# A change to a kernel

A Trainium2 kernel in raw Bass. Each change is traced through the code before it is run; then its result is given, and at the end why.

## The inputs

From the reference program:

~~~python
D_MODEL = 1024
BATCH = 1
SEQ = 256
DEPTH = 1
HEAD_DIM = 64
DSA_GROUPS = ((128, 1), (512, 4), (2048, 16))
DSA_HEADS_PER_GROUP = 4
DSA_HEADS = DSA_HEADS_PER_GROUP * len(DSA_GROUPS)
MOBA_HEADS = 8
MOBA_BLOCK = 256
MOBA_TOPK = 3
MOBA_Q_CHUNK = 64
D_FF = ((8 * D_MODEL // 3 + 127) // 128) * 128
DSA_WIDTH = DSA_HEADS * HEAD_DIM
MOBA_WIDTH = MOBA_HEADS * HEAD_DIM
DSA_OUT = DSA_HEADS_PER_GROUP * HEAD_DIM
IN_WIDTH = 3 * DSA_WIDTH + 3 * MOBA_WIDTH + 2 * D_MODEL
EPS = 1e-6
NEG = -1e30
f32 = jnp.float32
DEPTH_2 = 2
N_Q_A = 16
N_KV_A = 2
GROUP_A = N_Q_A // N_KV_A
WINDOW = 128
BLOCK = 128
N_H_B = 16
ROT_DIM = HEAD_DIM // 4
ROPE_THETA = 500000.0
D_FF_2 = -(-8 * D_MODEL // (3 * 256)) * 256
N_MIXERS = 2
N_A = (DEPTH_2 + 1) // 2
N_B = DEPTH_2 // 2
QKV_A = (N_Q_A + 2 * N_KV_A) * HEAD_DIM
QKV_B = 3 * N_H_B * HEAD_DIM
_drawn_inputs = setup_inputs
def setup_inputs(seed=0):
    out = dict(first_inputs(seed))
    for name, value in second_inputs(seed + 1).items():
        if name != "x":
            out[name + "_2"] = value
    return out
def setup_inputs(seed=0):
    import zlib
    import numpy as np
    out = dict(_drawn_inputs(seed))
    spreads = {}
    factors = {'norm_ffn1': 5.695,
     'norm_mix': 6.612,
     'norm_ffn2': 7.26,
     'norm_final': 2.768,
     'ada_b_2': 3.764,
     'norm1_g_2': 4.204,
     'q_norm_a_2': 8.0,
     'k_norm_a_2': 8.0,
     'sinks_a_2': 32.297,
     'norm2_g_2': 6.08}
    for name, (base, spread) in spreads.items():
        noise = np.random.default_rng([zlib.crc32(name.encode()), seed]).standard_normal(out[name].shape)
        drawn = base * np.exp(spread * noise) if base else spread * noise
        out[name] = __import__('jax').numpy.asarray(drawn.astype(out[name].dtype))
    for name, factor in factors.items():
        out[name] = (out[name] * factor).astype(out[name].dtype)
    return out
~~~

## The kernel

This version passes the check below. Parts that the changes do not touch are left out, as marked.

~~~python
from contextlib import ExitStack
import numpy as np
import concourse.bass as bass
from concourse import mybir
P = 128
S = 256
D = 1024
KD = D // P
FF = 2816
KF = FF // P
HD = 64
EPS = 1e-6
# ... lines 13 to 26 left out
TURNS = 3
# ... lines 28 to 62 left out
MIX3_OUTS = [(w, i) for i in range(KD) for w in ("k3", "v3", "q3")]
# ... lines 64 to 80 left out
LAST = {o: i for i, (o, k) in enumerate(TILES)}
# ... lines 82 to 105 left out
for _name, _n in (("g_ffn1", 8), ("g_mix", 8), ("g_ffn2", 8), ("g_fin", 8), ("n1", 16), ("n2", 16), ("adab", 96),
                  ("gq", 1), ("gqp", 1), ("gk", 1), ("gkp", 1), ("sink", 16)):
    VEC[_name] = (sum(n for _, n in VEC.values()), _n)
NVEC = sum(n for _, n in VEC.values())
CON = {}
for _name, _n in (("ident", P), ("ones", P), ("perm", P), ("tri", P), ("dmask", 3 * P), ("mask2", S), ("blk", 2),
                  ("invf", 1), ("dist", 4 * S)):
    CON[_name] = (sum(n for _, n in CON.values()), _n)
NCON = sum(n for _, n in CON.values())
def constants():
# ... lines 116 to 120 left out
    put("ident", i == j)
    put("ones", np.ones((P, P)))
# ... lines 123 to 128 left out
    put("tri", i > j)
# ... lines 130 to 177 left out
def two_blocks(nc: bass.Bass, x_in, stream, ada, con_in, c_in, pos_in, out):
    with ExitStack() as ctx:
        def sb(name, shape, dt=F32, scope=ctx):
            return scope.enter_context(nc.sbuf_tensor(name, shape, dt))
# ... lines 182 to 208 left out
        ps = ctx.enter_context(nc.psum_tensor("ps", [P, 8, 512], F32))
# ... lines 210 to 238 left out
        with ExitStack() as scope:
# ... lines 240 to 244 left out
            qt2 = sb("qt2", [P, TURNS, 4, S], F32, scope)
            s2 = sb("s2", [P, 4, 2, 2 + 3 * P], F32, scope)
            pT2 = sb("pT2", [P, 2, 2, 3 * P], F32, scope)
# ... lines 248 to 252 left out
            stk = sb("stk", [P, 32], F32, scope)
            nsink = sb("nsink", [P, 16], F32, scope)
            dgk = sb("dgk", [P, 2, S], F32, scope)
        with ExitStack() as scope:
            k3 = sb("k3", [P, 2, 2, S], F32, scope)
            q3 = sb("q3", [P, 2, 2, S], F32, scope)
            vt3 = sb("vt3", [P, 2, 2, S], F32, scope)
# ... lines 260 to 266 stand in the diff
        raw_in = [sem(f"raw_in{i}") for i in range(RAW)]
        first_in = [sem(f"first_in{i}") for i in range(2)]
        x_part = [sem(f"x_part{i}") for i in range(len(X_PARTS) - 1)]
        cond_in, pos_in_sem, ident_in, con_rest, stored = (sem(n) for n in ("cond_in", "pos_in", "ident_in", "con_rest", "stored"))
        hi_done, lo_done, gemm, ada_done = (sem(n) for n in ("hi_done", "lo_done", "gemm", "ada_done"))
        h_hi, h_lo, x_new, sq_done, ss_done = (sem(n) for n in ("h_hi", "h_lo", "x_new", "sq_done", "ss_done"))
        rs_sum, rs_var, rs_exp, rb_done, rf_exp, rf_done, rt_sum, rt_done, t_done = (
# ... lines 274 to 284 left out
        nsink_ok, sink2, s2_done, low2, exp2, norm2, t2_done, pT2_ok, pv2_done, o2_hi, o2_lo = (
            sem(n) for n in ("nsink_ok", "sink2", "s2_done", "low2", "exp2", "norm2", "t2_done", "pT2_ok", "pv2_done", "o2_hi", "o2_lo"))
        plain3, shifted3, vT3_done, v3_ok, z3_done, zm3, ln3, sp3, zr_hi, zr_lo, c3_done, d3, exp3, pv3_done, o3_hi, o3_lo, tri_ok = (
            sem(n) for n in ("plain3", "shifted3", "vT3_done", "v3_ok", "z3_done", "zm3", "ln3", "sp3", "zr_hi", "zr_lo", "c3_done", "d3", "exp3",
                             "pv3_done", "o3_hi", "o3_lo", "tri_ok"))
# ... lines 290 to 295 left out
        def k(name, i=0, n=None):
            n = CON[name][1] if n is None else n
            return con[:, CON[name][0] + i:CON[name][0] + i + n]
# ... lines 299 to 382 left out
        def _(e):
            at = [0]
            def tiles(upto, begin, operand):
                while at[0] < upto:
# ... lines 387 to 393 left out
                    if o[0] in PAIRED:
                        wh, wl = (ring(w, c, j * P, (j + 2) * P) for w in (whi, wlo))
                        for tt in range(2):
                            b, x_hi, x_lo = bank[:, tt * S:tt * S + S], r_hi[:, tt * P:tt * P + P], r_lo[:, tt * P:tt * P + P]
                            e.matmul(b, x_hi, wh, start=kt == 0 and tt == 0, stop=False, skip_group_check=True)
                            if j == 0 and tt == 0:
                                e.wait_ge(lo_done, c + 2)
                            e.matmul(b, x_hi, wl, start=False, stop=False, skip_group_check=True)
                            mm = e.matmul(b, x_lo, wh, start=False, stop=kt == KD - 1, skip_group_check=True)
                        at[0] = i + 2
                    else:
                        wh, wl = (ring(w, c, j * P, (j + 1) * P) for w in (whi, wlo))
                        shared = o[0] in ("wo2", "wo3") and o[1] % 2 == 1
                        e.matmul(bank, wh, r_hi, start=i == FIRST[o] and not shared, stop=False, skip_group_check=True)
                        e.matmul(bank, wh, r_lo, start=False, stop=False, skip_group_check=True)
                        if j == 0 or i == CH // 2 and c == 0:
                            e.wait_ge(lo_done, c + 2 if i else 1)
                        mm = e.matmul(bank, wl, r_hi, start=False, stop=i == LAST[o], skip_group_check=True)
                        at[0] = i + 1
                    if at[0] - 1 in MARKS:
                        mm.then_inc(gemm, 1)
# ... lines 415 to 425 left out
            def sums(s):
# ... lines 427 to 430 left out
                for i in range(n):
                    mm = e.matmul(bank[:, i * S:(i + 1) * S], k("ones"), ss[i][:], start=True, stop=True, skip_group_check=True)
                mm.then_inc(rs_sum, 1)
                e.wait_ge(rs_sum, s + 1)
            def root_columns():
                e.wait_ge(rb_done, 2)
                for tt in range(2):
                    mm = e.matmul(ps[:, 7, tt:tt + 1], Rb[:, tt * P:(tt + 1) * P], k("ident", 0, 1), start=True, stop=True, skip_group_check=True)
                mm.then_inc(rt_sum, 1)
# ... lines 440 to 485 left out
            def turn(dst, src, n):
                for j in range(n):
                    mm = e.transpose(dst[:, j * P:(j + 1) * P], src(j), k("ident"))
                return mm
            def times_values(pT, value, first, last):
                bank = ps[:, 7, :]
                for tt, cols in enumerate((slice(0, S), slice(P, S))):
                    for hh in range(2):
                        mm = e.matmul(bank[HD * hh:HD * hh + HD, cols], value(tt, hh), pT(hh)[:, S * tt:S + P * tt],
                                      start=first and tt == 0, stop=last and tt == 1, skip_group_check=True)
                return mm
            def mix1():
# ... lines 498 to 511 left out
                def upto(tick, tile=0):
                    tiles(c0 + tick * CH + tile, begin, operand)
                def scores(q, jp, hh):
                    half = slice(HD * hh, HD * hh + HD)
                    e.wait_ge(scaled1, SCALED1[("qa", 4 + jp)])
                    if q:
                        e.wait_ge(low1, 2 * q)
                    for tt in range(2):
                        for g in range(3):
                            i = 2 * g + jp
                            dst = ps[:, 3, g * P:(g + 1) * P] if tt == 0 else ps[:, 4 + g // 2, g % 2 * S:g % 2 * S + S]
                            mm = e.matmul(dst, q1[half, i, P * tt:P * tt + P], k1[half, i, 0:P + P * tt], start=True, stop=True,
                                          skip_group_check=True)
                    mm.then_inc(s1_done, 1)
                def pair_scores(p):
# ... lines 527 to 529 left out
                    for part in range(2):
                        for hh in range(2):
                            half = slice(HD * hh, HD * hh + HD)
                            mm = e.matmul(ps[:, 3 + hh, P * part:P + 2 * P * part], q1[half, i, P * part:P * part + P], k1[half, i, 0:P + P * part],
                                          start=True, stop=True, skip_group_check=True)
                    mm.then_inc(s1_done, 1)
                def keys_first(n, src):
                    if n:
                        e.wait_ge(pT1_ok, n)
                    turn(ps[:, 6, :], lambda j: src[:, j * P:(j + 1) * P], 3).then_inc(t1_done, 1)
                def outputs(no, i, turned, first, last):
                    e.wait_ge(pT1_ok, turned)
                    times_values(lambda hh: pT1[:, hh, :], lambda tt, hh: v1[:, tt, i * P + HD * hh:i * P + HD * hh + HD], first,
                                 last).then_inc(pv1_done, 1)
                def turns(jp, tick):
                    upto(tick)
# ... lines 546 to 549 left out
                    for g in range(3):
                        for hh in range(2):
                            u = 2 * g + hh
                            upto(tick + u // 4, u % 4 * 2)
                            if g and hh == 0:
                                outputs(3 * jp + g - 1, 2 * g - 2 + jp, 6 * jp + u, g == 1, False)
                            keys_first(6 * jp + u, sA[:, hh, g, :])
                    upto(tick + 1, 4)
                    outputs(3 * jp + 2, 4 + jp, 6 * jp + 6, False, True)
                upto(0, SUM_AT[1])
                sums(1)
                upto(5)
                root_columns()
                for q, (tick, jp, hh) in enumerate(SETS):
                    upto(tick)
                    scores(q, jp, hh)
                    if hh == 1:
                        turns(jp, tick + 3)
                for tick, p in PAIRS:
                    upto(tick)
                    pair_scores(p)
                    if p:
                        pair_turns(p - 1, upto, keys_first, outputs, tick, 3)
                pair_turns(3, upto, keys_first, outputs, 39, 6)
                upto(46)
            def pair_turns(p, upto, keys_first, outputs, tick, tile):
                upto(tick, tile)
# ... lines 577 to 579 left out
                for hh in range(2):
                    upto(tick, tile + 2 * hh)
                    keys_first(12 + 2 * p + hh, sA[:, hh, p % 2, :])
                upto(tick, tile + 4)
                outputs(6 + p, 6 + p, 12 + 2 * p + 2, True, True)
# ... lines 585 to 629 left out
            def mix2():
# ... lines 631 to 646 left out
                products = heads_product(3, o2hi, o2lo, o2_hi, o2_lo, free)
                def upto(tick, tile=0):
                    tiles(c0 + min(tick * CH + tile, 10 * CH), begin, operand)
                    if tick >= 10:
                        tiles(c0 + tick * CH + tile, *products)
                def turn_queries(n, w1, w2):
                    e.wait_ge(shifted2, 1 + 2 * n + 2 if n else 2)
                    if n == 2:
                        e.wait_ge(kT2_ok, 1)
                    elif n:
                        e.wait_ge(du2, n)
                    bank = ps[:, 2, :]
                    e.matmul(bank[:, 0:S], k("perm"), w1, start=True, stop=True, skip_group_check=True)
                    for tt in range(2):
                        mm = e.matmul(bank[:, S + 2 * tt:S + 2 * tt + 2], w2[:, tt * P:(tt + 1) * P], k("blk"), start=True, stop=True,
                                      skip_group_check=True)
                    mm.then_inc(x2_done, 1)
                def key_roots():
                    e.wait_ge(dgk_ok, 1)
                    e.wait_ge(du2, 2)
                    for hh in range(2):
                        mm = e.matmul(ps[HD * hh:HD * hh + HD, 2, 0:S], k("ones", 0, HD), dgk[:, hh, :], start=True, stop=True,
                                      skip_group_check=True)
                    mm.then_inc(kb2_done, 1)
                def scores(i):
                    e.wait_ge(f2, i + 2)
                    if i == 0:
                        e.wait_ge(kT2_ok, 1)
                        e.wait_ge(plain2, 5)
                    else:
                        e.wait_ge(low2, 4 * i)
                    for part in range(2):
                        for hh in range(2):
                            half = slice(HD * hh, HD * hh + HD)
# ... lines 681 to 695 stand in the diff
                        e.wait_ge(o2_lo, i)
                    else:
                        e.wait_ge(v2_ok, 1)
                    times_values(lambda hh: pT2[:, i % 2, hh, :], lambda tt, hh: v2[:, tt, HD * hh:HD * hh + HD], True, True).then_inc(pv2_done, 1)
                upto(0, SUM_AT[3])
                sums(3)
                upto(4)
                turn_queries(0, kt2[:, 1, :], kt2[:, 2, :])
                upto(4, 2)
                e.wait_ge(shifted2, 3)
# ... lines 706 to 728 stand in the diff
                operand = normed(5, S + 2)
                def begin(o, new):
                    n = MIX3_OUTS.index(o)
                    if new and n < 3:
                        e.wait_ge(x_new, 4 * KD + n + 1)
                    if new and n >= 5:
                        e.wait_ge(plain3, {5: 2, 6: 0, 7: 1}.get(n, n - 3) + 1)
                    return ps[:, mix3_bank(o), 0:S + 2]
                def free(m):
                    if m < 6:
                        e.wait_ge(plain3, 22 + m // 2)
                    else:
                        e.wait_ge(zm3, 16)
                products = heads_product(5, o3hi, o3lo, o3_hi, o3_lo, free)
                def upto(tick, tile=0):
                    tiles(c0 + min(tick * CH + tile, 24 * CH), begin, operand)
                    if tick >= 24:
# ... lines 746 to 754 stand in the diff
                    if i:
                        e.wait_ge(zm3, 2 * i)
                    for part in range(2):
                        for hh in range(2):
                            half = slice(HD * hh, HD * hh + HD)
                            mm = e.matmul(ps[:, 3 + hh, S * part:S + P * part], k3[half, b, 1, P * part:P * part + P], q3[half, b, 1, P * part:S],
                                          start=True, stop=True, skip_group_check=True)
                    mm.then_inc(z3_done, 1)
                def behind(i):
                    for hh in range(2):
                        n, c = 2 * (i % 2) + hh, ps[:, 5 + hh, :]
                        e.wait_ge(zr_lo, 2 * i + hh + 1)
                        if i == 0 and hh == 0:
                            e.wait_ge(tri_ok, 1)
                            e.wait_ge(plain3, 5)
# ... lines 770 to 797 stand in the diff
                mm = e.matmul(ps[:, 7, 0:S], Rb[:, 0:P], Rb[:], start=True, stop=True, skip_group_check=True)
            mm.then_inc(warmed, 1)
            ffn(0)
            down(0)
            mix1()
            up()
            wout()
# ... lines 805 to 813 left out
        def _(e):
            at = [1]
            def lo(upto):
                while at[0] < len(SEQ) and (SEQ[at[0]][0] == "a" or SEQ[at[0]][1] <= upto):
# ... lines 818 to 847 left out
            def rows_anew(s, part):
                e.wait_ge(rb_done, s + 1)
                a, b = part * KD // 2, (part + 1) * KD // 2
# ... lines 851 to 986 left out
            def rope_angles():
# ... lines 988 to 1003 left out
                for part in (c1, c2, c3):
                    then(e.scalar_tensor_tensor(b, c, -part, b, ALU.mult, ALU.add))
# ... lines 1006 to 1015 left out
            def mix1():
# ... lines 1017 to 1076 left out
                def heads_lo(n):
                    e.wait_ge(y1_hi, n + 1)
                    e.tensor_tensor(y1lo[:, n, :], ps[:, 7, 0:S], y1hi[:, n, :].bitcast(F32), ALU.subtract).then_inc(y1_lo, 1)
# ... lines 1080 to 1083 left out
                for t in range(46):
# ... lines 1085 to 1094 left out
                    for q, (tick, jp, hh) in enumerate(SETS):
# ... lines 1096 to 1099 left out
                        if hh and t == tick + 5:
                            heads_lo(jp)
                    for tick, p in PAIRS:
                        if t == tick + 3:
                            heads_lo(2 + p)
# ... lines 1105 to 1144 left out
            def mix2():
                c0 = C0["mix2"]
                e.tensor_scalar(nsink[:], v("sink", 0, 16), -1.0, None, ALU.mult).then_inc(nsink_ok, 1)
                def plain(o, dst, bias):
# ... lines 1149 to 1153 left out
                    e.tensor_tensor(dst, bank[:, 0:S], Rb[:], ALU.mult).then_inc(plain2, 1)
# ... lines 1155 to 1164 left out
                def key_roots():
                    e.wait_ge(r2_ok, 1)
                    for hh in range(2):
                        for tt in range(2):
                            g = e.tensor_scalar(dgk[:, hh, tt * P:(tt + 1) * P], k("ident"), stk[:, 2 * tt + hh:2 * tt + hh + 1], None, ALU.mult)
                    g.then_inc(dgk_ok, 1)
# ... lines 1171 to 1174 left out
                def softened(i):
# ... lines 1176 to 1179 left out
                    for hh in range(2):
                        for tt in range(2):
                            s = s2[:, b, hh, (1 if tt == 0 else 2 + P):(1 + P if tt == 0 else 2 + 3 * P)]
# ... lines 1183 to 1185 left out
                def normed(i):
# ... lines 1187 to 1190 left out
                    for hh in range(2):
                        e.wait_ge(v_step.sem, v_step.n - 1 + hh)
                        for tt in range(2):
                            s = s2[:, b, hh, (1 if tt == 0 else 2 + P):(1 + P if tt == 0 else 2 + 3 * P)]
                            t = e.tensor_scalar(s, s, mx2[:, b, hh, 4 + tt:5 + tt], None, ALU.mult)
                    t.then_inc(norm2, 1)
                def heads_lo(i):
                    e.wait_ge(o2_hi, i + 1)
                    e.tensor_tensor(o2lo[:, i, :], ps[:, 7, 0:S], o2hi[:, i, :].bitcast(F32), ALU.subtract).then_inc(o2_lo, 1)
                for t in range(1, 18):
# ... lines 1201 to 1215 left out
                    if t == 4:
                        roots(0, stk, None)
                        key_roots()
                    if 0 <= t - 7 < KD:
                        normed(t - 7)
                    if t - 10 in WO2_AT:
                        residuals(3, WO2_AT[t - 10], c0 + t + 3)
# ... lines 1223 to 1233 stand in the diff
                    if t == 12:
                        modulate(1)
                    if t == 14:
                        shift_lo(1)
                for ms in ((2, 3), (4, 5), (6, 7)):
                    residuals(3, ms, c0 + 20)
                lo(c0 + 21)
            def mix3():
                c0 = C0["mix3"]
                def plain(o):
# ... lines 1244 to 1249 left out
                    if i > 1:
                        if w[0] == "v":
                            e.wait_ge(vT3_done, i - 1)
# ... lines 1253 to 1256 left out
                    e.tensor_tensor((k3, q3, vt3)[j][:, b, 0, :], bank[:, 0:S], Rb[:], ALU.mult).then_inc(plain3, 1)
                def masked(i):
# ... lines 1259 to 1261 left out
                    for hh in range(2):
                        e.tensor_tensor(z3[:, 2 * (i % 2) + hh, 0, :], ps[:, 3 + hh, 0:3 * P], k("dmask"), ALU.add).then_inc(zm3, 1)
                def softplus(i):
                    for hh in range(2):
                        z = z3[:, 2 * (i % 2) + hh]
                        e.wait_ge(ln3, 2 * i + hh + 1)
                        e.scalar_tensor_tensor(z[:, 2, :], z[:, 0, :], 0.0, z[:, 1, :], ALU.max, ALU.add).then_inc(sp3, 1)
                    for hh in range(2):
                        z = z3[:, 2 * (i % 2) + hh]
                        v_step.mark(e.scalar_tensor_tensor(z[:, 3, :], z[:, 0, :], 0.0, z[:, 1, :], ALU.min, ALU.subtract))
                def low_part(i):
                    for hh in range(2):
                        n = 2 * (i % 2) + hh
                        e.wait_ge(zr_hi, 2 * i + hh + 1)
                        e.tensor_tensor(zr3[:, n, 1, :], z3[:, n, 2, :], zr3[:, n, 0, :].bitcast(F32), ALU.subtract).then_inc(zr_lo, 1)
                def logs(i):
                    for hh in range(2):
                        z = z3[:, 2 * (i % 2) + hh]
                        e.wait_ge(c3_done, 2 * i + hh + 1)
                        e.tensor_tensor(z[:, 1, :], z[:, 3, :], ps[:, 5 + hh, 0:3 * P], ALU.subtract).then_inc(d3, 1)
                def heads_lo(i):
                    e.wait_ge(o3_hi, i + 1)
                    e.tensor_tensor(o3lo[:, i, :], ps[:, 7, 0:S], o3hi[:, i, :].bitcast(F32), ALU.subtract).then_inc(o3_lo, 1)
                for t in range(1, 32):
                    i, phase = divmod(t - 1, 3)
# ... lines 1287 to 1289 left out
                    if t == 3:
                        for w in ("k3", "v3", "q3"):
                            plain((w, 0))
                    elif t > 3 and i < KD:
                        plain((("k3", "v3", "q3")[phase], i))
                    if t - 24 in WO2_AT:
                        residuals(5, WO2_AT[t - 24], c0 + t + 3)
                    if phase == 1 and 0 < i <= KD:
# ... lines 1298 to 1311 stand in the diff
                        shift_lo(3)
                for ms in ((2, 3), (4, 5), (6, 7)):
                    residuals(5, ms, c0 + 34)
                lo(c0 + 35)
            e.memset(Rb[:], 0.0).then_inc(zeroed, 1)
            v_step.mark(e.memset(shift[:], 0.0))
            e.wait_ge(x_part[0], 16)
# ... lines 1319 to 1338 left out
        def _(e):
            at = [1]
            def hi(upto):
                while at[0] < len(SEQ) and (SEQ[at[0]][0] == "a" or SEQ[at[0]][1] <= upto):
# ... lines 1343 to 1345 left out
                    if kind == "w":
# ... lines 1347 to 1349 left out
                        e.activation(ring(whi, n), raw[:, s % RAW, :], ACT.Copy).then_inc(hi_done, 1)
            def first_hi(i):
# ... lines 1352 to 1354 left out
                e.activation(ring(whi, 0)[:, a], raw[:, 0, a], ACT.Copy).then_inc(hi_done, 1)
            def exp_ln_table():
                e.add_instruction(mybir.InstLoadActFuncSet(name=nc.get_next_instruction_name(), act_func_set_id=EXP_LN_SET))
            def operand_hi(s, m):
# ... lines 1359 to 1362 left out
                e.activation(hhi[:, m, 0:S], x[:, m, :], ACT.Copy, scale=gain(s, m)).then_inc(h_hi, 1)
            def rows_hi(s, c, per, part):
                for m in range(part * KD // 2, (part + 1) * KD // 2):
# ... lines 1366 to 1368 left out
            def squares(s, m):
                for i in range(SQUARES[s]):
                    if m >= 3:
                        e.wait_ge(ss_done, sum_no(s, m - 2, i))
                    dst = ss[i][:] if m == 0 else sq[i][:, m % 2, :]
                    e.activation(dst, x[:, m, :], ACT.Square, scale=v("g_fin", m) if i else 1.0).then_inc(sq_done, 1)
# ... lines 1375 to 1391 left out
            def shift_hi(j):
# ... lines 1393 to 1395 left out
                e.activation(hhi[:, :, S:S + 2], shift[:, layer, half, :, :], ACT.Copy).then_inc(sh_hi, 1)
# ... lines 1397 to 1405 left out
            def hidden_hi(n, f):
                e.wait_ge(hid_f, n * KF + f + 1)
                e.activation(hidhi[:, f, :], hidf[:, f % 3, :], ACT.Copy).then_inc(hid_hi, 1)
# ... lines 1409 to 1452 left out
            def mix1():
                c0 = C0["mix1"]
                def values(i, o):
                    e.wait_ge(gemm, END[o])
                    if i == 0:
                        e.wait_ge(rt_done, 1)
                    bank = ps[:, mix1_bank(o), :]
                    for tt in range(2):
                        t = e.activation(v1[:, tt, i * P:(i + 2) * P], bank[:, tt * S:tt * S + S], ACT.Copy, scale=rtok[:, tt:tt + 1])
                    t.then_inc(valued1, 1)
                def exps(q, hh):
                    s, mx = sA[:, hh], st1[:, hh, :]
                    for tt in range(2):
                        e.wait_ge(low1, 2 * q + tt + 1)
                        e.activation(s[:, :, tokens(tt)], s[:, :, tokens(tt)], ACT.Exp, bias=mx[:, 4 + tt:5 + tt], scale=-1.0,
                                     accum_out=mx[:, 6 + tt:7 + tt]).then_inc(exp1, 1)
# ... lines 1469 to 1474 left out
                def turned(n):
                    e.wait_ge(t1_done, n + 1)
                    if n > 1:
                        e.wait_ge(pv1_done, n // 2)
                    e.activation(pT1[:, n % 2, :], ps[:, 6, 0:3 * P], ACT.Copy).then_inc(pT1_ok, 1)
                def heads_hi(n, product):
                    e.wait_ge(pv1_done, product)
                    e.activation(y1hi[:, n, :], ps[:, 7, 0:S], ACT.Copy).then_inc(y1_hi, 1)
                for t in range(46):
                    if t == 2:
                        estimate(1)
                    if t in (8, 10, 12):
                        values(t - 8, ("va", t - 8))
                    if t == 21:
                        values(6, ("vb", 0))
                    if t == 27:
                        values(8, ("vb", 2))
                    for q, (tick, jp, hh) in enumerate(SETS):
                        if hh and t == tick + 3:
                            for n in range(4):
                                turned(6 * jp + n)
                        if hh and t == tick + 4:
                            for n in range(4, 6):
                                turned(6 * jp + n)
                            heads_hi(jp, 3 * jp + 3)
                    hi(c0 + t + 4)
                    for q, (tick, jp, hh) in enumerate(SETS):
                        if t == tick:
                            exps(q, hh)
                    for tick, p in PAIRS:
                        if t == tick + 2:
                            turned(12 + 2 * p)
                            turned(12 + 2 * p + 1)
                    for tick, p in PAIRS:
                        if t == tick:
                            pair_exps(p)
                        if t == tick + 2:
                            heads_hi(2 + p, 6 + p + 1)
# ... lines 1513 to 1517 left out
            def up():
                c0 = C0["up"]
                def merged_hi(m):
                    e.wait_ge(mg_sum, m + 1)
                    e.activation(mghi[:, m, :], mg[:, m % 2, 0, :], ACT.Copy).then_inc(mg_hi, 1)
# ... lines 1523 to 1543 left out
            def mix2():
# ... lines 1545 to 1553 left out
                    e.wait_ge(a_step.sem, a_step.n)
                    e.activation(st[:, 8:12], st[:, 4:8], ACT.Exp, scale=-0.5).then_inc(exp2r, 1)
                def exps(i):
                    b = i % 4
                    for hh in range(2):
                        for tt in range(2):
                            e.wait_ge(low2, 4 * i + 2 * hh + tt + 1)
# ... lines 1561 to 1571 stand in the diff
                for t in range(1, 18):
                    if t == 2:
                        estimate(3)
                    if t == 12:
                        closing_estimate()
                    if t == 3:
                        shifted(1, kt2[:, 1, :], kt2[:, 2, :], kt2[:, 0, :], stk[:, 30:31])
                        shifted(2, vt2[:, 1, :], None, vt2[:, 0, :], stk[:, 31:32])
                    if 0 <= t - 3 < KD:
                        i = t - 3
                        if i >= TURNS:
                            e.wait_ge(f2, i - TURNS + 2)
                        shifted(i + 3, qt2[:, i % TURNS, 0, :], qt2[:, i % TURNS, 1, :], q2[:, i, :], st2[:, i, 30:31])
                    if t == 4:
                        estimate_roots(0, stk)
                        e.wait_ge(vT2_done, 1)
                        e.activation(v2[:], ps[:, 6, 0:S].rearrange("p (t f) -> p t f", t=2), ACT.Copy).then_inc(v2_ok, 1)
# ... lines 1589 to 1602 stand in the diff
                        operands(4, WO2_AT[t - 10])
                for ms in ((2, 3), (4, 5), (6, 7)):
                    operands(4, ms)
# ... lines 1606 to 1612 stand in the diff
                    e.wait_ge(plain3, MIX3_OUTS.index((w, i)) + 1)
                    e.activation(buf[:, b, 1, :], buf[:, b, 0, :], ACT.Identity, bias=st3[:, b, j:j + 1],
                                 scale=HD ** -0.5 if w[0] == "q" else 1.0).then_inc(shifted3, 1)
                def log_terms(i):
                    for hh in range(2):
                        z = z3[:, 2 * (i % 2) + hh]
                        e.wait_ge(zm3, 2 * i + hh + 1)
# ... lines 1620 to 1624 left out
                def high_part(i):
                    for hh in range(2):
                        n = 2 * (i % 2) + hh
                        e.wait_ge(sp3, 2 * i + hh + 1)
                        e.activation(zr3[:, n, 0, :], z3[:, n, 2, :], ACT.Copy).then_inc(zr_hi, 1)
                def exps(i):
                    for hh in range(2):
# ... lines 1632 to 1637 stand in the diff
                for t in range(1, 32):
                    i, phase = divmod(t - 1, 3)
                    if t == 2:
                        estimate(5)
                    if t == 3:
                        for w in ("k3", "v3", "q3"):
                            shifted(w, 0)
                    elif t > 3 and i < KD:
                        shifted(("k3", "v3", "q3")[phase], i)
                    if phase == 1:
# ... lines 1648 to 1663 stand in the diff
                        operands(6, WO2_AT[t - 24])
                for ms in ((2, 3), (4, 5), (6, 7)):
                    operands(6, ms)
                hi(c0 + 36)
            exp_ln_table()
            operand_hi(0, 0)
            first_hi(0)
# ... lines 1671 to 1697 left out
        def _(e):
# ... lines 1699 to 1723 left out
                    e.wait_ge(rope_ok, 1)
                e.tensor_tensor(w3, w1, rope[:, cos, :], ALU.mult).then_inc(cos2, 1)
            def rotated(n, w0, w3, w4):
                e.wait_ge(cos2, n + 1)
                e.wait_ge(du2, n + 1)
                e.tensor_tensor(w0, w3, w4, ALU.add).then_inc(f2, 1)
# ... lines 1730 to 1736 stand in the diff
                z.then_inc(sink2, 1)
            sums(0, range(1, KD))
            sums(1, range(1, KD))
            biases()
            sums(2, range(1, KD))
            sums(3, range(1, KD))
            for i in range(4):
# ... lines 1744 to 1746 left out
            for i in range(KD):
                w = qt2[:, i % TURNS]
# ... lines 1749 to 1757 left out
def layout(inputs):
# ... lines 1759 to 1771 left out
    w["q3"], w["k3"], w["v3"] = (a["wqkv_b_2"][0][:, i * D:(i + 1) * D] for i in range(3))
# ... lines 1773 to 1808 left out
~~~

## The check

Each version is built for the chip and then run in the instruction-level simulator with its race detector on. The run must end, and the outputs must be finite and agree with the reference within bounds. A version can fail by a data race, a semaphore race, a deadlock, NaN or inf, wrong values, a read of memory that it has not written, or a refusal by the build. The simulator fills memory that was never written with NaN and refuses most reads of bytes that still belong to an earlier tile.

## Change 1, to the kernel above

~~~diff
--- before.py
+++ after.py
@@ -260,7 +260,7 @@
             v3 = sb("v3", [P, 2, 2, P], F32, scope)
             z3 = sb("z3", [P, 4, 4, 3 * P], F32, scope)
             zr3 = sb("zr3", [P, 4, 2, 3 * P], F32R, scope)
-            trir = sb("trir", [P, P], F32R, scope)
+            trir = sb("trir", [P, 2, P], F32R, scope)
             o3hi = sb("o3hi", [P, KD, S], F32R, scope)
             o3lo = sb("o3lo", [P, KD, S], F32R, scope)
             st3 = sb("st3", [P, 2, 4], F32, scope)
@@ -681,15 +681,19 @@
                             mm = e.matmul(ps[:, 3 + hh, P * part:P + 2 * P * part], q2[half, i, P * part:P * part + P], kT2[half, 0:P + P * part],
                                           start=True, stop=True, skip_group_check=True)
                     mm.then_inc(s2_done, 1)
-                def keys_first(i, hh):
+                def keys_first(i):
                     e.wait_ge(norm2, i + 1)
-                    n = 2 * i + hh
-                    if n:
-                        e.wait_ge(pT2_ok, n)
+                    if i:
+                        e.wait_ge(pT2_ok, 2 * i)
                     else:
                         e.wait_ge(plain2, 6)
-                    s = s2[:, i % 4, hh, :]
-                    turn(ps[:, 6, :], lambda j: s[:, (1, 2 + P, 2 + 2 * P)[j]:(1, 2 + P, 2 + 2 * P)[j] + P], 3).then_inc(t2_done, 1)
+                    if i:
+                        e.wait_ge(o2_lo, i)
+                    for j in range(6):
+                        dst = ps[:, 6, j * P:(j + 1) * P] if j < 4 else ps[:, 7, (j - 2) * P:(j - 1) * P]
+                        o = (1, 2 + P, 2 + 2 * P)[j % 3]
+                        mm = e.transpose(dst, s2[:, i % 4, j // 3, o:o + P], k("ident"))
+                    mm.then_inc(t2_done, 1)
                 def outputs(i):
                     e.wait_ge(pT2_ok, 2 * i + 2)
                     if i:
@@ -706,23 +710,21 @@
                 turn(ps[:, 6, :], lambda j: vt2[:, 1, j * P:(j + 1) * P], 2).then_inc(vT2_done, 1)
                 upto(4, 6)
                 turn_queries(1, qt2[:, 0, 0, :], qt2[:, 0, 1, :])
-                for t in range(5, 16):
-                    if 0 <= t - 6 < KD:
-                        upto(t)
+                upto(5, 2)
+                key_roots()
+                upto(5, 4)
+                turn_queries(2, qt2[:, 1, 0, :], qt2[:, 1, 1, :])
+                for t in range(6, 16):
+                    upto(t, 1)
+                    if t - 6 < KD:
                         scores(t - 6)
-                    if t == 5:
-                        upto(t, 2)
-                        key_roots()
-                    if 0 <= t - 8 < KD:
-                        upto(t, 3)
+                    if t > 7:
                         outputs(t - 8)
-                    if 0 < t - 4 < KD:
-                        upto(t, 4)
+                    upto(t, 4)
+                    if t - 4 < KD:
                         turn_queries(t - 3, qt2[:, (t - 4) % TURNS, 0, :], qt2[:, (t - 4) % TURNS, 1, :])
-                    for hh in range(2):
-                        if 0 <= t - 7 < KD:
-                            upto(t, 5 + 2 * hh)
-                            keys_first(t - 7, hh)
+                    if 0 <= t - 7 < KD:
+                        keys_first(t - 7)
                 upto(18)
             def mix3():
                 c0 = C0["mix3"] * CH
@@ -746,9 +748,12 @@
                         tiles(c0 + tick * CH + tile, *products)
                 def turn_values(i):
                     e.wait_ge(shifted3, 3 * i + 2)
-                    if i > 1:
-                        e.wait_ge(o3_lo, i - 1)
-                    turn(ps[:, 7, :], lambda j: vt3[:, i % 2, 1, j * P:(j + 1) * P], 2).then_inc(vT3_done, 1)
+                    if i:
+                        e.wait_ge(zm3, 2 * i)
+                        e.wait_ge(v3_ok, i)
+                    for j in range(2):
+                        mm = e.transpose(ps[:, 3 + j, 3 * P:4 * P], vt3[:, i % 2, 1, j * P:(j + 1) * P], k("ident"))
+                    mm.then_inc(vT3_done, 1)
                 def scores(i):
                     b = i % 2
                     e.wait_ge(shifted3, 3 * i + 3)
@@ -770,28 +775,32 @@
                         if i:
                             e.wait_ge(d3, 2 * i - 1 + hh)
                         for part in range(2):
-                            e.matmul(c[:, 0:3 * P], trir[:], zr3[:, n, part, :], start=part == 0, stop=False, skip_group_check=True)
-                        e.matmul(c[:, P:S], k("ones"), z3[:, n, 2, S:3 * P], start=False, stop=True, skip_group_check=True).then_inc(c3_done, 1)
+                            e.matmul(c[:, 0:3 * P], trir[:, 0, :], zr3[:, n, part, :], start=part == 0, stop=False, skip_group_check=True)
+                        for part in range(2):
+                            mm = e.matmul(c[:, P:S], trir[:, 1, :], zr3[:, n, part, S:3 * P], start=False, stop=part == 1, skip_group_check=True)
+                        mm.then_inc(c3_done, 1)
                 def outputs(i):
                     e.wait_ge(exp3, 2 * i + 2)
-                    e.wait_ge(v3_ok, min(i + 2, KD))
+                    e.wait_ge(v3_ok, i + 1)
+                    if i:
+                        e.wait_ge(o3_lo, i)
                     times_values(lambda hh: z3[:, 2 * (i % 2) + hh, 1, :], lambda tt, hh: v3[:, i % 2, tt, HD * hh:HD * hh + HD], True,
                                  True).then_inc(pv3_done, 1)
                 upto(0, SUM_AT[5])
                 sums(5)
-                for i in range(KD + 2):
-                    if 0 < i <= KD:
-                        upto(3 * i + 1)
-                        scores(i - 1)
+                for i in range(1, KD + 1):
+                    upto(3 * i + 1)
+                    if i > 2:
+                        outputs(i - 3)
                     if i > 1:
-                        upto(3 * i + 2, 2)
-                        outputs(i - 2)
-                    if 0 < i <= KD:
-                        upto(3 * i + 3, 6)
-                        behind(i - 1)
-                    if i < KD:
-                        upto(3 * i + 3, 7)
-                        turn_values(i)
+                        behind(i - 2)
+                    turn_values(i - 1)
+                    scores(i - 1)
+                upto(27, 6)
+                outputs(KD - 2)
+                behind(KD - 1)
+                upto(29, 2)
+                outputs(KD - 1)
                 upto(32)
             e.wait_ge(zeroed, 1)
             for _ in range(WARM):
@@ -1223,11 +1232,11 @@
                     lo(c0 + t + 3)
                     if 0 <= t - 6 < KD:
                         softened(t - 6)
+                    if 0 <= t - 8 < KD:
+                        heads_lo(t - 8)
                     if 0 <= t - 4 < KD:
                         i = t - 4
                         partner(i + 1, qt2[:, i % TURNS, 3, :], 1, st2[:, i, :])
-                    if 0 <= t - 8 < KD:
-                        heads_lo(t - 8)
                     if 0 <= t - 4 < KD:
                         i = t - 4
                         roots(i + 1, st2[:, i, :], -(HD ** -0.5))
@@ -1298,14 +1307,18 @@
                         softplus(i - 1)
                     lo(c0 + t + 3)
                     if phase == 0 and 0 < i <= KD:
+                        if i > 2:
+                            heads_lo(i - 3)
+                        if i > 1:
+                            logs(i - 2)
                         masked(i - 1)
-                    if phase == 1:
-                        if 0 < i <= KD:
-                            low_part(i - 1)
-                        if i > 1:
-                            heads_lo(i - 2)
-                    if phase == 2 and 0 < i <= KD:
-                        logs(i - 1)
+                    if phase == 1 and 0 < i <= KD:
+                        low_part(i - 1)
+                    if t == 27:
+                        heads_lo(KD - 2)
+                        logs(KD - 1)
+                    if t == 29:
+                        heads_lo(KD - 1)
                     if t == 25:
                         modulate(3)
                     if t == 27:
@@ -1561,11 +1574,13 @@
                             s = s2[:, b, hh, (0 if tt == 0 else 1 + P):(1 + P if tt == 0 else 2 + 3 * P)]
                             e.activation(s, s, ACT.Exp, bias=mx2[:, b, hh, tt:tt + 1], scale=-1.0,
                                          accum_out=mx2[:, b, hh, 2 + tt:3 + tt]).then_inc(exp2, 1)
-                def turned(i, hh):
-                    e.wait_ge(t2_done, 2 * i + hh + 1)
+                def turned(i):
+                    e.wait_ge(t2_done, i + 1)
                     if i > 1:
                         e.wait_ge(pv2_done, i - 1)
-                    e.activation(pT2[:, i % 2, hh, :], ps[:, 6, 0:3 * P], ACT.Copy).then_inc(pT2_ok, 1)
+                    both = pT2[:, i % 2].rearrange("p h c -> p (h c)")
+                    e.activation(both[:, 0:4 * P], ps[:, 6, :], ACT.Copy).then_inc(pT2_ok, 1)
+                    e.activation(both[:, 4 * P:6 * P], ps[:, 7, S:2 * S], ACT.Copy).then_inc(pT2_ok, 1)
                 def heads_hi(i):
                     e.wait_ge(pv2_done, i + 1)
                     e.activation(o2hi[:, i, :], ps[:, 7, 0:S], ACT.Copy).then_inc(o2_hi, 1)
@@ -1589,14 +1604,12 @@
                     if 0 <= t - 8 < KD:
                         heads_hi(t - 8)
                     hi(c0 + t + 4)
-                    if 0 <= t - 7 < KD:
-                        turned(t - 7, 0)
                     if 0 <= t - 6 < KD:
                         exps(t - 6)
+                    if 0 <= t - 7 < KD:
+                        turned(t - 7)
                     if 0 <= t - 4 < KD:
                         estimate_roots(t - 4 + 1, st2[:, t - 4, :])
-                    if 0 <= t - 7 < KD:
-                        turned(t - 7, 1)
                     if t == 13:
                         shift_hi(1)
                     if t - 10 in WO2_AT:
@@ -1606,7 +1619,8 @@
                 hi(c0 + 22)
             def mix3():
                 c0 = C0["mix3"]
-                e.activation(trir[:], k("tri"), ACT.Copy).then_inc(tri_ok, 1)
+                e.activation(trir[:, 0, :], k("tri"), ACT.Copy)
+                e.activation(trir[:, 1, :], k("ones"), ACT.Copy).then_inc(tri_ok, 1)
                 def shifted(w, i):
                     j, b = "kqv".index(w[0]), i % 2
                     buf = (k3, q3, vt3)[j]
@@ -1632,6 +1646,10 @@
                         z = z3[:, 2 * (i % 2) + hh, 1, :]
                         e.wait_ge(d3, 2 * i + hh + 1)
                         e.activation(z, z, ACT.Exp).then_inc(exp3, 1)
+                def values(i):
+                    e.wait_ge(zm3, 2 * i + 2)
+                    e.wait_ge(vT3_done, i + 1)
+                    e.activation(v3[:, i % 2, :, :], ps[:, 3:5, 3 * P:4 * P], ACT.Copy).then_inc(v3_ok, 1)
                 def heads_hi(i):
                     e.wait_ge(pv3_done, i + 1)
                     e.activation(o3hi[:, i, :], ps[:, 7, 0:S], ACT.Copy).then_inc(o3_hi, 1)
@@ -1648,16 +1666,18 @@
                         if 0 < i <= KD:
                             high_part(i - 1)
                     hi(c0 + t + 4)
-                    if phase == 1 and i > 1:
-                        heads_hi(i - 2)
                     if phase == 0 and 0 < i <= KD:
+                        if i > 2:
+                            heads_hi(i - 3)
+                        if i > 1:
+                            exps(i - 2)
+                        values(i - 1)
                         log_terms(i - 1)
-                    if phase == 2:
-                        if 0 < i <= KD:
-                            exps(i - 1)
-                        if i < KD:
-                            e.wait_ge(vT3_done, i + 1)
-                            e.activation(v3[:, i % 2, :, :], ps[:, 7, 0:S].rearrange("p (t f) -> p t f", t=2), ACT.Copy).then_inc(v3_ok, 1)
+                    if t == 27:
+                        heads_hi(KD - 2)
+                        exps(KD - 1)
+                    if t == 29:
+                        heads_hi(KD - 1)
                     if t == 26:
                         shift_hi(3)
                     if t - 24 in WO2_AT:
@@ -1730,7 +1750,7 @@
             def sinks(i):
                 e.wait_ge(nsink_ok, 1)
                 if i >= 4:
-                    e.wait_ge(t2_done, 2 * (i - 4) + 2)
+                    e.wait_ge(t2_done, i - 3)
                 for hh in range(2):
                     for c in (0, P + 1):
                         z = e.tensor_copy(s2[:, i % 4, hh, c:c + 1], nsink[:, i + KD * hh:i + KD * hh + 1])
~~~

### Trace

1. The hunks, in order.
 - `trir` grows from [P,P] to [P,2,P] (512 B to 1024 B per partition).
 - mix2 PE: `keys_first(i)` does six transposes into banks 6 and 7, waits `pT2_ok`, `o2_lo`, and increments `t2_done` once. The tick loop is rearranged.
 - mix3 PE: `turn_values` moves to columns 3P:4P of banks 3 and 4. `behind` uses `trir[:, 1]` with `zr3`. `outputs` waits `v3_ok` i+1 and `o3_lo` i. The loop is skewed.
 - DVE: mix2 `heads_lo` moves earlier; mix3 `heads_lo`, `logs` move.
 - ACT: `turned(i)` makes two copies; `exps` precedes it. `trir` gets two writes, `values(i)` is new, and `heads_hi`/`exps` move.
 - Pool: `sinks` waits `t2_done` i-3.

2. Indices of `keys_first`. j=0..3 write bank 6, columns 0:512. j=4 and 5 write bank 7, columns 256:384 and 384:512. `j // 3` selects the head, and the offsets 1, 130, 258 repeat. `both[:, 0:4*P]` takes bank 6 and `both[:, 4*P:6*P]` takes `ps[:, 7, S:2*S]`. The flattening is contiguous in `pT2`, so all six blocks land in their order.

3. Can bank 7 be written while it is read in mix2? For i=1 the PE has issued `outputs(0)`, then `e.wait_ge(o2_lo, 1)` covers `heads_lo(0)`, which itself waited for `o2_hi` 1. `outputs(1)` then waits `pT2_ok` 4, so both copies of `turned(1)` are over. `keys_first(2)` waits `pT2_ok` 4 before bank 6. At i=7 the values are 14, 7 and 16. For i=0, `norm2` 1 follows exps on ACT, which follow the `v2` copy out of bank 6 and the early estimate. Closed. The `pT2` slot is covered by `pv2_done` i-1.

4. Does `t2_done` count correctly? `sinks(4)` waits 1, i.e. `keys_first(0)`; `sinks(7)` waits 4. `turned(i)` waits i+1. These match one increment per head pair.

5. Is there a cycle in mix2? At t=8, DVE runs `plain` for q2 5, `normed(1)`, lo, `softened(2)`, `heads_lo(0)`, `partner(5)`, `roots(5)`. PE runs `scores(2)`, `outputs(0)`, `turn_queries(5)`, `keys_first(1)`. ACT runs `shifted(8)` behind `f2` 4, `heads_hi(0)`, hi, `exps(2)`, `turned(1)`, `estimate_roots(5)`. `turned(1)` needs `keys_first(1)`, which needs `norm2` 2 and `o2_lo` 1. Both are on DVE before `roots(5)`, the step that waits for ACT's `estimate_roots(5)`, behind `turned(1)`. Moving `heads_lo` ahead of `partner` keeps it so. `outputs(0)` needs `turned(0)` from t=7. At t=14 `keys_first(7)` follows `outputs(6)`; at t=15 only `outputs(7)` remains. No cycle.

6. mix3 banks 3 and 4. Transposes use columns 384:512, scores 0:256 and 256:384, so they are disjoint. Every one is a completed write, and per the Trainium skill's PSUM page `first_mm` clears bits and leaves data, so a later start does not hurt the transposed values. `values(i)` waits `zm3` 2i+2, after both `masked` reads and hence after `scores(i)`; no DVE or PE access to these banks is pending. `turn_values(i+1)` waits `zm3` 2i+2 and `v3_ok` i+1. For i=0 no wait on the banks exists, but `shifted3` 2 follows `plain3`, which DVE issues after the down2 residuals. The source `ps[:, 3:5, 3*P:4*P]` has shape [P,2,P], equal to `v3[:, i % 2]`.

7. Is `v3` overwritten early? `values(i)` reuses the slot of i-2. In loop index i+1, ACT first runs `heads_hi(i-2)`, waiting `pv3_done` i-1. For i=7 that is 6, so `outputs(5)` is over. The same wait precedes `log_terms(i)`, which overwrites `z3[..,1]`.

8. Do the wo3 products collide with `values(7)`? `free(m)` for m≥6 waits `zm3` 16, as does `values(7)`, which reads bank 3 afterwards. If m=6 (apparently bank 3) started before `behind(7)`, nothing would order the two. `outputs(7)` waits `v3_ok` 8 at `upto(29, 2)`, product tile 42. Its tile points 30 and 42 are 6·5 and 6·7, which fits six outputs over kt 0..6 first, with m=6 and 7 beginning at tile 42 or later. The tile order itself is left out; the printed lines show no failure here.

9. `behind`. `c3_done` still rises once per hh. `d3` 2i-1+hh frees bank 5+hh. `zr_lo` implies the high part. The first start covers 0:3P; the two ones-products accumulate on P:S. Ones times high plus low replaces ones times `z3[..,2]`, the same sum within rounding. Operands are both F32R, as in the existing pair.
 Are `zr3` slots safe? `high_part(i)` waits for `softplus(i)`, which DVE issues after `logs(i-1)`, and that waited for `c3_done` 2i. `z3[..,3]` is read by `logs(i-1)` in the same earlier place.

10. Ordering in mix3. Index 3: PE runs `upto(10)`, `outputs(0)`, `behind(1)`, `turn_values(2)`, `scores(2)`. `outputs(0)` needs `exp3` 2, from ACT at index 2, which needs `logs(0)` on DVE at index 2, after `behind(0)`. `behind(1)` needs `low_part(1)` at t=8. DVE then does `heads_lo(0)`, `logs(1)`, `masked(2)`; ACT does `heads_hi(0)`, `exps(1)`, `values(2)`, `log_terms(2)`. Each wait reaches backward.
 Last: t=25 covers `outputs(5)`, `behind(6)`, `scores(7)`. t=27 covers `outputs(6)`, `behind(7)`, with `exps(6)` from t=25. t=29 covers `outputs(7)`, with `exps(7)` from t=27. With six tiles per kt, tiles before 30 need heads 0..4 only and tiles before 42 need up to 6, all issued. Bank 7 is guarded by `o3_lo` i.

11. `plain` for v waits `vT3_done` i-1. At i=3 it needs `turn_values(1)`, issued at tick 7, before the PE reaches output 10. `plain3` bank reuse is thus not blocked.

12. Memory under `trir`. The mix3 scope places it at 51200 to 52224 bytes from the scope start, possibly over mix2 buffers. ACT writes it after `operands(4, (6, 7))`, which follows the residuals of the last wo2 product, so mix2 PE reads are over. `tri_ok` hangs on the second write; the Trainium skill calls ScalarE's queue strict FIFO, so it covers the first. Growth is 512 B.

13. Weighing. No fault is met in the printed lines. The riskiest new access is ACT's read of banks 3 and 4 in `values(i)`, closed by `e.wait_ge(zm3, 2 * i + 2)` before it and `e.wait_ge(v3_ok, i)` after it. The residual doubt is step 8's product order, which `outputs(7)`'s `v3_ok` wait appears to cover. The forecast is a pass.

Verdict before the run: it passes the check (chance of passing: 80 in 100).

### Result

The version failed with a data race.

~~~text
PsumBankConflict: PSUM bank conflict (core 0): Activation READ(ps) and the earlier PE WRITE(ps) both use PSUM bank 3, partitions 0-31, and nothing orders them: the earlier instruction is PE instruction #7696 and engine Activation is only synchronized with PE instructions through #7648.
Prior Instruction I-9998 :  PE Matmult out=[dt.float32@ps_set+1792:[[4096, 128], [1, 256]]] in=[dt.float32r@o3hi_set+512:[[2048, 128], [1, 256]], dt.float32r@wlo_set+1936:[[7184, 128], [1, 128]]] start_tensor_calc=False stop_tensor_calc=False tile_size=(128, 128) tile_position=(0, 0)  update:S[gemm]++1
Current Instruction I-16719 : ACT Activation wait:S[vT3_done]>=8 out=[dt.float32@v3_set+256:[[512, 128], [1, 256]]] in=[dt.float32@ps_set+1920:[[4096, 128], [512, 2], [1, 128]], 0, 1, 0] func=ActivationFunctionType.Copy  update:S[v3_ok]++1
~~~

## Trying a fix

The message sets ACT's read in `values(7)` (`vT3_done` 8, `v3` offset 256) against PE #7696, which wrote columns 256:512 of bank 3 earlier. Its operand is `o3hi` kt=2, so it is an odd wo3 output, likely m=7. Step 8 named this collision but assumed these products begin at tile 42, after `outputs(7)`. The 48 instructions from #7648 fit 16 three-matmul tiles after `scores(7)`: tile 23, likely kt 0..2 of m=6 and 7 at tiles 18..23. `free` waits only `zm3` 16, meaning DVE has read the scores. The change put the transposed values into columns 384:512, and `values(7)` reads them after that same count. A repair must hold bank 3's products until that read ends; `free` is where they claim the bank, and `v3_ok` reaching `KD` reports it.

~~~diff
--- before.py
+++ after.py
@@ -742,4 +742,5 @@
                     else:
                         e.wait_ge(zm3, 16)
+                        e.wait_ge(v3_ok, KD)
                 products = heads_product(5, o3hi, o3lo, o3_hi, o3_lo, free)
                 def upto(tick, tile=0):
~~~

`v3_ok` reaches 8 only when `values(7)` has completed, so PE cannot overwrite the last transposed block in bank 3. The new risk is a cycle. The message speaks against one: at `values(7)` ACT depends on PE only through #7648, ahead of the products that now wait. No count or space total changes. A second fault hidden behind this one, in the skewed tail or the following stage, remains possible, but the printed waits look closed. Chance of passing: 86 in 100.

The patched version passed the check.

The run confirms that holding bank 3's products until the eighth `values` copy closes the race, and it met no cycle; the patched version was not run on a chip. It cures the fault and keeps the whole change. What it gives up is that these products may start beside `values(7)`. `e.wait_ge(zm3, 16)` is now implied by `v3_ok` 8. Tiles 18..23 remain a guess at left-out lines.

## Why change 1 failed

One increment that releases two instructions does not order them with each other. Here `zm3` 16 releases both the product that claims bank 3 and `values(7)`, and before the patch neither waited for the other. The rule rests on the message's "nothing orders them" and on the two printed waits.

In the kernel before the change the v copy read bank 7, so `masked(7)` on DVE was the last reader of the score banks and `zm3` 16 was enough.

A chip is harmed too: the columns overlap, so v may be lost before it is copied, and the Trainium skill's PSUM page says simultaneous use of one bank and quadrant raises `PSUM_COLLISION` and mostly spoils the read.

The trace in hindsight. Step 8 named the right pair and then closed it on a guess: "six outputs over kt 0..6 first, with m=6 and 7 beginning at tile 42 or later". That order was inferred from where `outputs` calls were placed, not from any printed order. The message refutes it: the product precedes the read in `values(7)`, while `outputs(7)` at tile 42 waits for that read.

`outputs(7)`'s wait on `v3_ok` orders only what the PE issues after it. The product's own printed guard, `e.wait_ge(zm3, 16)`, equals a wait in `values(7)` and names no ACT increment, so the edge was missing unless the product came after `behind(7)`. Step 8 therefore could not say that "the printed lines show no failure here". The patched version adds that edge in `free`.

Step 6 is false in "no DVE or PE access to these banks is pending": it looked at scores and transposes and skipped the products. Step 10's count, "With six tiles per kt, tiles before 30 need heads 0..4 only", rests on the same guess. Step 13 named the right access but closed it with `zm3` before the read and `v3_ok` i after it. The second wait covers only what the PE issues from the next `turn_values` on, and no `turn_values` follows `values(7)`.

To carry over. When a change gives a PSUM bank a new reader on another engine, check that each later writer is ordered after that reader's completion, by its own guard or by an earlier wait on its engine; an increment that releases both does not order them with each other.
